# A change to a kernel

A Trainium2 kernel in raw Bass. Each change is traced through the code before it is run; then its result is given, and at the end why.

## The inputs

From the reference program:

~~~python
D_MODEL = 2048
BATCH = 1
SEQ = 256
DEPTH = 1
HEAD_DIM = 64
A_HEADS = 16
A_KV_HEADS = 4
A_WINDOW = 128
A_BLOCK = 128
B_HEADS = 8
B_BLOCK = 256
B_TOPK = 3
B_QCHUNK = 32
C_HEADS = 8
C_LATENT = 128
IDX_HEADS = 8
IDX_DIM = 32
C_TOPK_MAX = 256
C_QCHUNK = 128
REL_BUCKETS = 32
REL_MAX_DIST = 2048
N_ATTN_HEADS = A_HEADS + B_HEADS + C_HEADS
PEER_HEADS = 8
PEER_KEYS = 128
PEER_N = PEER_KEYS * PEER_KEYS
PEER_QDIM = 256
PEER_TOPK = 16
PEER_TCHUNK = 128
EPS = 1e-6
NEG = -1e30
IN_SPLITS = (A_HEADS * HEAD_DIM, A_KV_HEADS * HEAD_DIM, A_KV_HEADS * HEAD_DIM,
             B_HEADS * HEAD_DIM, B_HEADS * HEAD_DIM, B_HEADS * HEAD_DIM,
             C_HEADS * HEAD_DIM, C_LATENT, IDX_HEADS * IDX_DIM, IDX_DIM, IDX_HEADS,
             D_MODEL, D_MODEL, D_MODEL)
IN_COLS = sum(IN_SPLITS)
kernel_name = "hybrid_gated_swa_moba_dsa_peer"
_drawn_inputs = setup_inputs
def setup_inputs(seed: int = 0) -> dict:
    key = jax.random.key(seed)
    ks = jax.random.split(key, 18)
    def nrm(k, shape, scale):
        return jax.random.normal(k, shape, jnp.float32) * scale
    L = DEPTH
    return {
        "x": nrm(ks[0], (BATCH, SEQ, D_MODEL), 1.0),
        "rel_bias": nrm(ks[1], (REL_BUCKETS, N_ATTN_HEADS), 0.5),
        "g_mix": 1.0 + nrm(ks[2], (L, D_MODEL), 0.02),
        "w_in": nrm(ks[3], (L, D_MODEL, IN_COLS), D_MODEL ** -0.5),
        "a_sinks": nrm(ks[4], (L, A_HEADS), 0.5),
        "c_lat_gain": 1.0 + nrm(ks[5], (L, C_LATENT), 0.02),
        "c_w_uk": nrm(ks[6], (L, C_LATENT, C_HEADS, HEAD_DIM), C_LATENT ** -0.5),
        "c_w_uv": nrm(ks[7], (L, C_LATENT, C_HEADS, HEAD_DIM), C_LATENT ** -0.5),
        "w_br_a": nrm(ks[8], (L, A_HEADS * HEAD_DIM, D_MODEL), (A_HEADS * HEAD_DIM) ** -0.5),
        "w_br_b": nrm(ks[9], (L, B_HEADS * HEAD_DIM, D_MODEL), (B_HEADS * HEAD_DIM) ** -0.5),
        "w_br_c": nrm(ks[10], (L, C_HEADS * HEAD_DIM, D_MODEL), (C_HEADS * HEAD_DIM) ** -0.5),
        "w_out": nrm(ks[11], (L, D_MODEL, D_MODEL), D_MODEL ** -0.5),
        "g_ffn": 1.0 + nrm(ks[12], (L, D_MODEL), 0.02),
        "peer_w_q": nrm(ks[13], (L, D_MODEL, PEER_HEADS * PEER_QDIM), D_MODEL ** -0.5),
        "peer_sub_keys": nrm(ks[14], (L, PEER_HEADS, 2, PEER_KEYS, PEER_QDIM // 2), (PEER_QDIM // 2) ** -0.5),
        "peer_u": nrm(ks[15], (L, PEER_N, D_MODEL), D_MODEL ** -0.5),
        "peer_v": nrm(ks[16], (L, PEER_N, D_MODEL), 0.25),
        "g_final": 1.0 + nrm(ks[17], (D_MODEL,), 0.02),
    }
def setup_inputs(seed=0):
    import zlib
    import numpy as np
    out = dict(_drawn_inputs(seed))
    spreads = {}
    factors = {'a_sinks': 23.462, 'c_lat_gain': 5.347, 'g_ffn': 10.319, 'g_final': 7.969}
    for name, (base, spread) in spreads.items():
        noise = np.random.default_rng([zlib.crc32(name.encode()), seed]).standard_normal(out[name].shape)
        drawn = base * np.exp(spread * noise) if base else spread * noise
        out[name] = __import__('jax').numpy.asarray(drawn.astype(out[name].dtype))
    for name, factor in factors.items():
        out[name] = (out[name] * factor).astype(out[name].dtype)
    return out
~~~

## The kernel

This version passes the check below. Parts that the changes do not touch are left out, as marked.

~~~python
import math
from contextlib import ExitStack
import numpy as np
import concourse.bass as bass
from concourse import mybir
F32 = mybir.dt.float32
FR = mybir.dt.float32r
U32 = mybir.dt.uint32
ALU = mybir.AluOpType
ACT = mybir.ActivationFunctionType
AX = mybir.AxisListType
P = 128
T, D = 256, 2048
NT = T // P
NK = D // P
HD = 64
# ... lines 17 to 21 left out
PH, PKEYS, PTOP = 8, 128, 16
EPS = 1e-6
# ... lines 24 to 38 left out
GB = GA + D
GC = GB + D
NRAW, NHL = 4, 2
# ... lines 42 to 45 left out
WIDE = 512
NWIDE = D // WIDE
# ... lines 48 to 55 left out
PICKS = PH * PTOP
GTOK = 4
GROUPS = P // GTOK
NWQ = 4
ACT_GROUP_AT = {(8, 3): 0, (8, 5): 1, (8, 8): 2, (8, 11): 3, (8, 14): 4, (9, 1): 5, (9, 4): 6, (9, 7): 7, (9, 10): 8, (9, 13): 9,
                (10, 1): 10, (10, 4): 11, (10, 7): 12, (10, 10): 13, (10, 13): 14, (11, 1): 15, (11, 3): 16, (11, 6): 17, (11, 9): 18}
DVE_GROUP_AT = {(9, 6): 0, (9, 11): 1, (10, 1): 2, (10, 6): 3, (10, 11): 4, (10, 15): 5, (11, 0): 6, (11, 1): 7, (11, 5): 8,
                (11, 6): 9, (11, 10): 10, (11, 11): 11, (11, 12): 12}
ACT_GROUPS, DVE_GROUPS = len(ACT_GROUP_AT), len(DVE_GROUP_AT)
W_INC = 48
RING = 4
NU = NT * PH
RING_U = 8
N_EARLY = 12
N_LATE = NU - N_EARLY
# ... lines 71 to 79 stand in the diff
def on_pool(u, k):
    return u >= 2 and k in (2, 7, 12) and (u, k) not in ((2, 2), (7, 12), (11, 12))
def quiet(u, k):
    return on_pool(u, k) or on_pool(u, k - 1) or on_pool(u, k - 2)
def dve_dots(u, k):
    return sum(1 for at in EARLY if at <= (u, k) and not on_pool(*at))
def pool_dots(u, k):
    return sum(1 for at in EARLY if at <= (u, k) and on_pool(*at))
EARLY_DOTS = dve_dots(N_EARLY, 0)
def slot_order():
    freed = sorted(range(len(EARLY)), key=lambda n: n + (4.5 if on_pool(*EARLY[n]) else 0))
    slots = list(range(RING_U))
    for n in range(RING_U, len(EARLY)):
        slots.append(slots[freed[n - RING_U]])
    return freed, slots
FREED, SLOT = slot_order()
def pick_plan():
    plan, done = {}, PICK_STEPS
    for u in range(N_EARLY):
        open_at = [k for k in range(PTOP) if (3 <= k < 10 if u == 0 else not quiet(u, k))]
        count = STEPS_BY_UNIT.get(u, 20)
        for n, k in enumerate(open_at):
# ... lines 102 to 107 left out
def bucket_onehots():
# ... lines 109 to 114 left out
    for n, keep in enumerate([(d >= 0) & (d < A_WINDOW), d >= 0]):
        out[np.where(keep, bucket, BUCKETS), n, np.arange(384)] = 1.0
    return out
def build(nc, x, rel_bias, g_mix, w_in, a_sinks, c_lat_gain, c_w_uk, c_w_uv, w_br_a, w_br_b, w_br_c,
# ... lines 119 to 122 left out
    def at(name, kib, shape, dt=F32):
        return nc.alloc_sbuf_tensor_at(name, shape, dt, offset=base + int(kib * K))
    def sem(name):
        return ctx.enter_context(nc.semaphore(name))
    act_hi = at("act_hi", 0, [P, NK, T], FR)
    act_lo = at("act_lo", 16, [P, NK, T], FR)
    w_hi = at("w_hi", 32, [P, NHL, NK, P], FR)
    w_lo = at("w_lo", 48, [P, NHL, NK, P], FR)
# ... lines 131 to 145 left out
    stat = at("stat", 205.0625, [P, 7, 8])
# ... lines 147 to 149 left out
    xin = at("xin", 96, [P, NT, D])
    junk0 = at("junk0", 112, [P, D])
# ... lines 152 to 168 left out
    mg_hi = at("mg_hi", 160, [P, NK * T], FR)
    mg_lo = at("mg_lo", 176, [P, NK * T], FR)
    mtmp = at("mtmp", 192, [P, 2, 3, T])
    msum = at("msum", 198, [P, NRAW, T])
    x1 = at("x1", 96, [P, NT, D])
    subk = at("subk", 112, [P, 2 * PH, P])
    gffn = at("gffn", 120, [P, D])
    junk = at("junk", 144, [P, D])
    wq_raw = at("wq_raw", 0, [P, NWQ, NK, 2 * P])
    ct = at("ct", 0, [P, NT, PKEYS, P])
    u_ring = at("u_ring", 64, [P, RING_U, D])
    h2 = at("h2", 128, [P, NT, D])
    sc = at("sc", 144, [P, NU * 2 * PKEYS])
    h2T = at("h2T", 160, [P, NK, T])
    ones = at("ones", 160, [P, 2, 2, GTOK, PKEYS])
    ones_d = at("ones_d", 144, [P, 2, 2, GTOK, PKEYS])
    qp_st = at("qp_st", 176, [P, 2, T])
    sc_w = at("sc_w", 178, [P, 2, PKEYS])
    sc_r = at("sc_r", 179, [P, 2, PKEYS])
# ... lines 188 to 198 left out
    tp = at("tp", 202.5, [P, PTOP], U32)
    thl = at("thl", 202.5625, [P, 2, PTOP], U32)
    early_dots = at("early_dots", 186, [P, N_EARLY, PTOP])
    late_dots = at("late_dots", 203.125, [P, 2, PTOP])
    dots = [early_dots[:, u] if u < N_EARLY else late_dots[:, u % 2] for u in range(NU)]
    gel = at("gel", 203.25, [P, 2, PTOP])
    coef = at("coef", 203.375, [P, 2, PTOP])
    tsum = at("tsum", 203.625, [P, NU])
    ntop = at("ntop", 203.6875, [P, 1])
    rsum_u = at("rsum_u", 203.75, [P, 1])
    one_col = at("one_col", 203.875, [P, 1])
    one_root = at("one_root", 205.25, [P, 1])
# ... lines 211 to 217 stand in the diff
    v_hi = [at(f"v_hi{i}", kib, [P, D], FR) for i, kib in enumerate(VH_AT)]
    c_hi = [at(f"c_hi{i}", kib, [P, NT, P], FR) for i, kib in enumerate((205.46875, 202.0625))]
# ... lines 220 to 226 stand in the diff
    h2p = [ps[:, 4 * (1 - t):4 * (1 - t) + 4, :].rearrange("p a b -> p (a b)") for t in range(NT)]
    bias_dram = nc.dram_tensor("bias_by_distance", (32, 384), F32, kind="Internal")
    onehot_dram = nc.inline_tensor(bucket_onehots(), name="bucket_onehots").ap()
    bias_d = bias_dram.ap()
    x1_d = nc.dram_tensor("x1_kept", (P, NT, D), F32, kind="Internal").ap()
    bias_full = nc.dram_tensor("bias_by_query", (32, P, T), F32, kind="Internal").ap()
    x_in = [sem(f"x_in{t}") for t in range(NT)]
    const_in = sem("const_in")
    sink_in = sem("sink_in")
    uk_in = sem("uk_in")
    raw_in = [sem(f"raw_in{i}") for i in range(NRAW)]
    wq_in = [sem(f"wq_in{i}") for i in range(NWQ)]
    ident_ok = sem("ident_ok")
    pads_ok = sem("pads_ok")
    relx_ok = sem("relx_ok")
    hi_done = sem("hi_done")
# ... lines 243 to 249 stand in the diff
    rt_ok = sem("rt_ok")
    xn_ok = sem("xn_ok")
    pre_pe = sem("pre_pe")
    pre_ev = sem("pre_ev")
    bias_out = sem("bias_out")
    bias_sk = sem("bias_sk")
    xt_pe = sem("xt_pe")
    xt_hi = sem("xt_hi")
    xt_lo = sem("xt_lo")
    cn_ok = sem("cn_ok")
    turn_pe = sem("turn_pe")
    turn_ev = sem("turn_ev")
# ... lines 262 to 311 left out
    row_in = [sem(f"row_in{i}") for i in range(RING)]
    row_ok = sem("row_ok")
    ch_ok = sem("ch_ok")
# ... lines 315 to 335 left out
    v_in = [sem(f"v_in{i}") for i in range(RING)]
    vh_ok = sem("vh_ok")
    vl_ok = sem("vl_ok")
    acc_ok = sem("acc_ok")
    fin_pe = sem("fin_pe")
    res_in = [sem(f"res_in{t}") for t in range(NT)]
    sum_ok = sem("sum_ok")
    fin_in = sem("fin_in")
    o_ok = sem("o_ok")
# ... lines 345 to 352 left out
    u_tab, v_tab = peer_u[0], peer_v[0]
    def span(start, size):
        return slice(start, start + size) if isinstance(start, int) else bass.ds(start, size)
    def wait(eng, s, value):
        if not isinstance(value, int) or value > 0:
            eng.wait_ge(s, value)
    def gate_on(eng, s, value, passed):
        if isinstance(value, int):
            return wait(eng, s, value)
        eng.wait_ge(s, value)
        eng.sem_inc(passed, 1)
    def row_slot(n):
# ... lines 365 to 370 stand in the diff
        if n < LATE_OPS:
            eng.wait_ge(dot_ok, EARLY_DOTS + n + 1)
        else:
            eng.wait_ge(row_ok, n - LATE_OPS + 1)
    def attention_bodies(eng, body):
        for kind, (first, bodies, _) in LOOPS.items():
            start = 0
            if first == 0:
                body(kind, 0, 0)
                start = 1
            with eng.Fori(start, bodies) as i:
                body(kind, i, i + first)
    def peeled(eng, count, body):
        body(0)
        with eng.Fori(1, count) as i:
# ... lines 386 to 392 left out
    def _(sp):
# ... lines 394 to 399 left out
        for n, c in enumerate(FIRST_COLS):
            wait(sp, lo_done, n - NRAW + 1)
            sp.dma_start(raw[:, n % NRAW], w_in_v[:, :, c:c + P]).then_inc(raw_in[n % NRAW], W_INC)
        def body(kind, i, b):
            qcol = LOOPS[kind][2]
            cols = [2 * P * i + qcol, 2 * P * i + (qcol + P)]
            cols += [2 * P * b + (g + P * par) for par in range(2) for g in (GA, GB, GC)]
            for j, c in enumerate(cols):
# ... lines 408 to 423 left out
        sp.dma_start(gffn[:, :], g_ffn.to_broadcast([P, D])).then_inc(x1_in, 16)
# ... lines 425 to 439 left out
        def load_v(n):
            sp.dma_start(v_raw[n % RING][:, :], v_blocks[n]).then_inc(v_in[n % RING], 16)
# ... lines 442 to 449 left out
        for n in range(RING, PKEYS):
            sp.wait_ge(acc_ok, n - RING + 1)
            load_v(n)
            if n == 2 * V_FEW + RING - 1:
                for t in range(NT):
                    sp.dma_start(x1f[t][:, :], x1_d[:, t, :]).then_inc(res_in[t], 16)
            if n == 3 * V_FEW + RING - 1:
                sp.dma_start(gfin[:, :], g_final.rearrange("(a d) -> a d", a=1).to_broadcast([P, D])).then_inc(fin_in, 16)
        for t in range(NT):
            for h in range(2):
                cols = slice(D // 2 * h, D // 2 * (h + 1))
                sp.wait_ge(o_ok, 2 * t + h + 1)
                sp.dma_start(out_v[:, t, cols], outst[t][:, cols]).then_inc(out_in, 16)
        sp.wait_ge(out_in, 16 * 2 * NT)
    @block.gpsimd
    def _(pool):
# ... lines 466 to 471 left out
        def mask_bias(g):
# ... lines 473 to 476 left out
            nc.gpsimd.tensor_tensor(cbias[:, :, 0:T], bias_st[:, g % 2], m1, ALU.add).then_inc(cb_ok, 1)
            nc.gpsimd.tensor_tensor(cbias[:, :, T:3 * P], bias_st[:, g % 2, :, P:T], m0, ALU.add).then_inc(cb_ok, 1)
# ... lines 479 to 497 left out
        def merge(i):
            for j in range(NRAW):
                m = NRAW * i + j
                wait(pool, m_lo, m - NRAW + 1)
                pool.wait_ge(m_mul, m + 1)
                nc.gpsimd.tensor_tensor(mtmp[:, j % 2, 0], mtmp[:, j % 2, 0], mtmp[:, j % 2, 1], ALU.add).then_inc(m_sum, 1)
                pool.wait_ge(m_sum, 2 * m + 1)
                nc.gpsimd.tensor_tensor(msum[:, j], mtmp[:, j % 2, 0], mtmp[:, j % 2, 2], ALU.add).then_inc(m_sum, 1)
# ... lines 506 to 510 left out
        def products(n):
            pool.wait_ge(u_in[SLOT[n]], u_count(n))
            for c in range(NWIDE):
                if c % 2 == 0:
                    pool.wait_ge(dot_ok, dve_dots(*EARLY[n + 1 + c // 2]))
                cols = u_ring[:, SLOT[n], WIDE * c:WIDE * c + WIDE]
                last = nc.gpsimd.tensor_tensor(cols, cols, h2[:, n // (PTOP * PH), WIDE * c:WIDE * c + WIDE], ALU.mult)
            last.then_inc(prod_ok, 1)
        for n, (u, k) in enumerate(EARLY):
            if k == 0:
                pool.wait_ge(idx_ok, u + 1)
            if n == RING:
                pool.wait_ge(x1_out, 16)
            if u < 2:
                wait(pool, dot_ok, n - RING + 1)
# ... lines 526 to 536 left out
        for n in range(2 * LATE_OPS):
# ... lines 538 to 542 left out
            elif n in (14, 15):
                pool.wait_ge(acc_ok, V_FEW)
            else:
                op_done(pool, n - 2 if n < 14 else n - RING)
            gather(row_ring[row_slot(n)][:, :], u_tab if n < LATE_OPS else v_tab, unit, k).then_inc(row_in[row_slot(n)], 16)
    @block.scalar
    def _(act):
# ... lines 550 to 552 left out
        def high(n0, j):
            wait(act, blk_done, n0 + (j - NHL + 1))
            act.wait_ge(raw_in[j % NRAW], landed(n0, j))
            nc.scalar.activation(w_hi[:, j % NHL], raw[:, j % NRAW], ACT.Copy).then_inc(hi_done, 1)
        def root(q, cols):
            act.wait_ge(ve_ok, q + 1)
            nc.scalar.activation(stat[:, q, 4:4 + cols], stat[:, q, 2:2 + cols], ACT.Sqrt).then_inc(rt_ok, 1)
        for t in range(NT):
            act.wait_ge(x_in[t], 16)
            wait(act, ssq_ok, t)
            nc.scalar.activation(junk0[:, :], xin[:, t], ACT.Square, accum_out=stat[:, t, 0:1]).then_inc(ssq_ok, 1)
# ... lines 564 to 577 left out
        def turned(n):
# ... lines 579 to 581 left out
            if n == 0:
                nc.scalar.activation(clat[:, :, :], rows, ACT.Copy).then_inc(turn_ev, 1)
                act.wait_ge(turn_ev, 1)
                for t in range(NT):
                    i = nc.scalar.activation(junk0[:, P * t:P * t + P], clat[:, t], ACT.Square, accum_out=stat[:, 2, t:t + 1])
                i.then_inc(ssq_ok, 1)
# ... lines 588 to 591 left out
        for n in range(N_FIRST):
# ... lines 593 to 596 left out
            if n in TURNED:
                r = TURNED.index(n)
                wait(act, turn_pe, r - 1)
# ... lines 600 to 633 left out
            if 5 <= n < 11:
                unit = n - 5
                act.wait_ge(lg_pe, unit + 1)
                wait(act, lg_use, unit - 1)
                nc.scalar.activation(relu_st[:, unit % 2], ps[:, S_BANK + unit % 2, :], ACT.Relu, scale=IDX_SCALE).then_inc(lg_ev, 1)
        turned(N_FIRST - 1)
        def body(kind, i, b):
# ... lines 641 to 645 left out
            def queries(par):
                act.wait_ge(blk_done, n0 + (par + 1))
                wait(act, s_done, 2 * b + (par - 1))
                nc.scalar.activation(q_st[0:64, par, 0], ps[0:64, J + par, 0:T], ACT.Copy).then_inc(q_ready, 1)
                nc.scalar.activation(q_st[64:P, par, 1], ps[64:P, J + par, 0:T], ACT.Copy).then_inc(evac_done, 1)
            def exps(par):
                act.wait_ge(nm_ok, 2 * b + (par + 1))
                for hh in range(2):
                    for t in range(NT):
                        cols = slice(T, 3 * P) if t == 0 else slice(0, T)
                        ins = nc.scalar.activation(probs[:, par, hh, cols], probs[:, par, hh, cols], ACT.Exp,
                                                   bias=smax[:, par, 1, t, hh:hh + 1], accum_out=rsum[:, par, t, hh:hh + 1])
# ... lines 658 to 660 left out
            def probs_t(par):
                act.wait_ge(pt_done, 2 * b + (par + 1))
                wait(act, pv_done, 2 * b + par)
# ... lines 664 to 706 left out
        for c in range(NWIDE):
# ... lines 708 to 712 left out
            for t in range(NT):
                wait(act, sq_ok, 2 * c + t - 1)
                last = nc.scalar.activation(junk[:, span(WIDE * (2 * (c % 2) + t), WIDE)], x1[:, t, WIDE * c:WIDE * (c + 1)], ACT.Square,
                                            accum_out=part[:, t, c:c + 1])
# ... lines 717 to 730 left out
        def exps_of(u):
# ... lines 732 to 734 left out
            nc.scalar.activation(cw_all[:, span(PTOP * u, PTOP)], ts[:, :], ACT.Exp, bias=ntop[:, 0:1],
                                 accum_out=tsum[:, u:u + 1]).then_inc(ex_ok, 1)
        def scores_of(u):
# ... lines 738 to 741 left out
            wait(act, top_ok, u)
            nc.scalar.activation(sc_w[:, :, :], sc[:, span(2 * PKEYS * u, 2 * PKEYS)].rearrange("p (s k) -> p s k", s=2),
                                 ACT.Copy).then_inc(sw_ok, 1)
        def squared(u):
            act.wait_ge(dot_ok, dve_dots(u, PTOP) if u < N_EARLY else EARLY_DOTS + PTOP * (u - N_EARLY + 1))
            wait(act, sum_dot, pool_dots(u, PTOP) if u < N_EARLY else 0)
            nc.scalar.activation(gel[:, 0], dots[u], ACT.Square, scale=2.0 * math.sqrt(0.044715)).then_inc(sqd_ok, 1)
# ... lines 749 to 755 left out
        for w in range(2):
            act.wait_ge(hq_pe, 3 + w)
            nc.scalar.activation(sc[:, PKEYS * w:PKEYS * w + PKEYS], ps[:, S_BANK + w, 0:PKEYS], ACT.Copy).then_inc(hq_ev, 1)
# ... lines 759 to 762 left out
        for w in range(2 * PH):
            t0 = 1 if w < 2 else 0
            act.wait_ge(blk_done, N_WQ + w + 1)
            wait(act, s2_pe, w - 1)
            nc.scalar.activation(qp_st[:, w % 2, P * t0:T], ps[:, J + w % 2, P * t0:T], ACT.Copy).then_inc(qp_ev, 1)
            act.wait_ge(s2_pe, w + 1)
            nc.scalar.activation(sc_by_tile[:, t0:NT, PKEYS * w:PKEYS * w + PKEYS],
                                 ps[:, S_BANK + w % 2, PKEYS * t0:2 * PKEYS].rearrange("p (t k) -> p t k", t=NT - t0),
# ... lines 771 to 790 left out
        def sum_of(u, k):
            act.wait_ge(prod_ok, pool_dots(u, k))
            slot = u_ring[:, SLOT[PTOP * u + k]]
            nc.scalar.activation(slot, slot, ACT.Copy, scale=0.5, accum_out=early_dots[:, u, k:k + 1]).then_inc(sum_dot, 1)
        def picks_turned(tile):
# ... lines 796 to 798 left out
            else:
                for half in range(2):
                    rows = slice(HD * half, HD * half + HD)
# ... lines 802 to 804 left out
        def matrices(G):
            act.wait_ge(c_pe, G + 1)
            nc.scalar.activation(ct[:, 0, :, GTOK * G:GTOK * G + GTOK], ps[:, 6 + G % 2].rearrange("p (t i) -> p i t", t=GTOK),
                                 ACT.Copy).then_inc(c_ev, 1)
        def dve_group_out(j):
            act.wait_ge(dc_pe, j + 1)
            tok = GTOK * (ACT_GROUPS + j)
            nc.scalar.activation(ct[:, 0, :, tok:tok + GTOK], ps[:, 4 + j % 2].rearrange("p (t i) -> p i t", t=GTOK),
                                 ACT.Copy).then_inc(dc_ev, 1)
        def one_hots(G):
            wait(act, c_pe, G - 1)
# ... lines 816 to 844 left out
                if step == 7 and u > 3:
                    exps_of(u)
                    if u + 1 < NU:
                        scores_of(u + 1)
            if k in (6, 11) and on_pool(c, k - 4):
                sum_of(c, k - 4)
            if (c, k) in ACT_GROUP_AT:
                one_hots(ACT_GROUP_AT[c, k])
            if DVE_GROUP_AT.get((c, k), 0):
                dve_group_out(DVE_GROUP_AT[c, k] - 1)
        matrices(ACT_GROUPS - 1)
        dve_group_out(DVE_GROUPS - 1)
# ... lines 857 to 864 stand in the diff
        tanh_of(N_EARLY - 1)
        picks_turned(1)
        def late_matrices(g):
            act.wait_ge(c_pe, ACT_GROUPS + g + 1)
            for half in range(2):
                tok = HD * half + GTOK * g
                last = nc.scalar.activation(ct[:, 1, :, tok:tok + GTOK], ps[:, 4 + 2 * (g % 2) + half].rearrange("p (t i) -> p i t", t=GTOK), ACT.Copy)
            last.then_inc(c_ev, 1)
        for g in range(LATE_GROUPS):
            late_matrices(g)
        act.wait_ge(c_ev, ACT_GROUPS + LATE_GROUPS)
        act.wait_ge(dc_ev, DVE_GROUPS)
        for b in range(PKEYS):
            if b >= NHL:
                high_v(b)
            nc.scalar.activation(c_hi[b % NHL][:, :, :], ct[:, :, b], ACT.Copy).then_inc(ch_ok, 1)
            for n in OPS_AT[b - 1] if b else ():
                if n < LATE_OPS and n % PTOP == PTOP - 1:
                    squared(N_EARLY + n // PTOP)
# ... lines 884 to 891 stand in the diff
        def mean_root(q, cols, count, summed=False):
            s = stat[:, q]
            if not summed:
                dve.wait_ge(ssq_ok, SSQ[q])
            nc.vector.tensor_scalar(s[:, 2:2 + cols], s[:, 0:cols], 1.0 / count, EPS, ALU.mult, ALU.add).then_inc(ve_ok, 1)
            dve.wait_ge(rt_ok, q + 1)
            nc.vector.reciprocal(s[:, 6:6 + cols], s[:, 4:4 + cols])
            dve.drain()
            nc.vector.tensor_tensor(s[:, 4:4 + cols], s[:, 6:6 + cols], s[:, 6:6 + cols], ALU.mult)
            dve.drain()
            nc.vector.tensor_tensor(s[:, 4:4 + cols], s[:, 4:4 + cols], s[:, 2:2 + cols], ALU.mult)
            dve.drain()
            nc.vector.tensor_scalar(s[:, 4:4 + cols], s[:, 4:4 + cols], -0.5, 1.5, ALU.mult, ALU.add)
            dve.drain()
            nc.vector.tensor_tensor(s[:, 6:6 + cols], s[:, 6:6 + cols], s[:, 4:4 + cols], ALU.mult)
            dve.drain()
        def low(n0, j):
            dve.wait_ge(hi_done, n0 + (j + 1))
            nc.vector.tensor_tensor(w_lo[:, j % NHL], raw[:, j % NRAW], w_hi[:, j % NHL].bitcast(F32), ALU.subtract).then_inc(lo_done, 1)
# ... lines 911 to 913 left out
        for t in range(NT):
            mean_root(t, 1, D)
            nc.vector.tensor_scalar(xin[:, t], xin[:, t], stat[:, t, 6:7], None, ALU.mult).then_inc(xn_ok, 1)
        low(0, 0)
        for k in range(NK):
            dve.wait_ge(xt_hi, k + 1)
            nc.vector.scalar_tensor_tensor(out=act_lo[:, k], in0=ps[:, 2 + k % 4, 0:T], scalar=gains[:, k:k + 1],
                                           in1=act_hi[:, k].bitcast(F32), op0=ALU.mult, op1=ALU.subtract).then_inc(xt_lo, 1)
        low(0, 1)
        def add_logits(unit):
# ... lines 924 to 926 left out
            for m, h in enumerate(heads):
                src = relu_st[:, unit % 2, width * m:width * m + width]
                if h == 0:
                    last = nc.vector.tensor_scalar(part, src, iw[:, t, h:h + 1], None, ALU.mult)
                else:
                    last = nc.vector.scalar_tensor_tensor(out=part, in0=src, scalar=iw[:, t, h:h + 1], in1=part, op0=ALU.mult, op1=ALU.add)
                if m == len(heads) - 1:
                    last.then_inc(lg_use, 1)
                dve.drain()
        def take8(t):
            part = score[:, 0:T] if t else score[:, T:3 * P]
            nc.vector.max(top8[:, :], part)
            dve.drain()
            nc.vector.match_replace(part, top8[:, :], part, TAKEN)
            dve.drain()
        rounds = [(t, r) for r in range(C_TOPK // 8) for t in range(NT)]
        per_block = {11: rounds[0:3], 12: rounds[3:6], 13: rounds[6:9], 14: rounds[9:12], 15: rounds[12:16]}
        for n in range(N_FIRST):
            if n + 2 <= N_FIRST:
                low(0, n + 2)
            if n == 1:
                mean_root(2, 2, LATENT)
                for t in range(NT):
                    nc.vector.tensor_scalar(clat[:, t], clat[:, t], stat[:, 2, 6 + t:7 + t], None, ALU.mult).then_inc(cn_ok, 1)
# ... lines 951 to 960 left out
        nc.vector.tensor_scalar(dsa_mask[:, :], score[:, :], TAKEN / 2, NEG / SCALE, ALU.is_gt, ALU.mult).then_inc(mask_ok, 1)
        def body(kind, i, b):
            n0 = 8 * b + N_FIRST
            def softmax(par):
# ... lines 965 to 970 left out
                for hh in range(2):
                    for t in range(NT):
                        cols = slice(0, T) if t else slice(T, 3 * P)
                        if kind == "c":
                            bias = cbias[:, hh, cols]
                        else:
                            bias = bias_st[:, par, hh] if t else bias_st[:, par, hh, P:T]
                        last = nc.vector.tensor_tensor_reduce(out=probs[:, par, hh, cols], in0=ps[:, S_BANK + hh, cols], in1=bias,
                                                              scale=SCALE, scalar=TAKEN, op0=ALU.add, op1=ALU.max,
                                                              accum_out=smax[:, par, 0, t, hh:hh + 1])
                last.then_inc(s_read, 1)
                dve.drain()
                if kind == "a":
# ... lines 984 to 986 left out
                    dve.drain()
                last = nc.vector.tensor_scalar(smax[:, par, 1], smax[:, par, 0], -1.0, None, ALU.mult)
                if kind == "a":
                    dve.drain()
                    for t in range(NT):
                        last = nc.vector.tensor_tensor(esink[:, par, t], smax[:, par, 1, t], sinks, ALU.add)
                last.then_inc(nm_ok, 1)
            def outputs(par):
                dve.wait_ge(e_done, 2 * b + (par + 1))
                if kind == "a":
                    nc.vector.tensor_tensor(rsum[:, par], rsum[:, par], esink[:, par], ALU.add)
                    dve.drain()
                nc.vector.reciprocal(rsum[:, par], rsum[:, par])
                dve.drain()
                dve.wait_ge(pv_done, 2 * b + (par + 1))
                wait(dve, ot_done, 2 * b + par)
                nc.vector.tensor_tensor(o_st[:, :, :].rearrange("p t (h d) -> p t h d", h=2),
                                        ps[:, O_BANK, 0:2 * P].rearrange("p (t h d) -> p t h d", t=NT, h=2),
                                        rsum[:, par].unsqueeze(3).to_broadcast([P, NT, 2, HD]), ALU.mult).then_inc(o_done, 1)
# ... lines 1006 to 1019 left out
        for c in range(4):
            dve.wait_ge(y_hi, c + 1)
            nc.vector.tensor_tensor(act_lo[:, 4 * c:4 * c + 4], yT[:, 4 * T * c:4 * T * (c + 1)].rearrange("p (k t) -> p k t", t=T),
                                    act_hi[:, 4 * c:4 * c + 4].bitcast(F32), ALU.subtract).then_inc(y_lo, 1)
        low(N_BR, 1)
        def merge(i):
            for j in range(NRAW):
                m = NRAW * i + j
                dve.wait_ge(blk_done, m + (N_BR + 1))
                wait(dve, m_sum, 2 * m - 2)
                nc.vector.scalar_tensor_tensor(out=mtmp[:, j % 2, 0:2].rearrange("p g t -> p (g t)"), in0=gates[:, span(3 * T * m, 2 * T)],
                                               scalar=1.0, in1=ps[:, J + j % 2, :], op0=ALU.add, op1=ALU.mult)
                nc.vector.scalar_tensor_tensor(out=mtmp[:, j % 2, 2], in0=gates[:, span(3 * T * m + 2 * T, T)], scalar=1.0,
                                               in1=ps[:, S_BANK + j % 2, 0:T], op0=ALU.add, op1=ALU.mult).then_inc(m_mul, 1)
                low(NRAW * i + N_BR, j + 2)
                dve.wait_ge(m_hi, m + 1)
                nc.vector.scalar_tensor_tensor(out=mg_lo[:, span(T * m, T)], in0=msum[:, j], scalar=0.5,
                                               in1=mg_hi[:, span(T * m, T)].bitcast(F32), op0=ALU.mult, op1=ALU.subtract).then_inc(m_lo, 1)
        peeled(dve, NK // NRAW, merge)
        for c in range(NWIDE):
# ... lines 1040 to 1045 left out
            cols = x1[:, :, WIDE * c:WIDE * (c + 1)]
            nc.vector.tensor_tensor(cols, cols, ps[:, 2 * (c % 2):2 * (c % 2) + 2, :], ALU.add).then_inc(x1_ok, 1)
# ... lines 1048 to 1050 left out
        for t in range(NT):
            nc.vector.tensor_reduce(stat[:, 3 + t, 0:1], part[:, t, :], AX.X, ALU.add)
        dve.drain()
        for t in range(NT):
            mean_root(3 + t, 1, D, summed=True)
            nc.vector.scalar_tensor_tensor(out=h2[:, t], in0=x1[:, t], scalar=stat[:, 3 + t, 6:7], in1=gffn[:, :],
                                           op0=ALU.mult, op1=ALU.mult).then_inc(h2_ok, 1)
# ... lines 1058 to 1061 left out
        def pick_step(u, step):
# ... lines 1063 to 1065 left out
            dve.drain()
# ... lines 1067 to 1076 left out
            elif step == 3:
                for s in range(2):
                    nc.vector.max_index(ti[:, s, 8:16], tv[:, s, 8:16], sc_r[:, s])
                wait(dve, ex_ok, u)
                nc.vector.tensor_tensor(cand[:, :, :], tv[:, 0].unsqueeze(2).to_broadcast([P, PTOP, PTOP]),
                                        tv[:, 1].unsqueeze(1).to_broadcast([P, PTOP, PTOP]), ALU.add)
# ... lines 1083 to 1097 left out
            elif step == 10:
                nc.vector.tensor_tensor(pick[:, :, :, :], pick[:, :, :, :], ti[:, :, :].unsqueeze(2).to_broadcast([P, 2, PTOP, PTOP]),
                                        ALU.mult)
            elif step == 11:
                nc.vector.tensor_reduce(key_all[:, :, span(PTOP * u, PTOP)], pick[:, :, :, :], AX.X, ALU.add)
            elif step == 12:
                nc.vector.scalar_tensor_tensor(out=idx_all[:, span(PTOP * u, PTOP)], in0=key_all[:, 0, span(PTOP * u, PTOP)],
                                               scalar=float(PKEYS), in1=key_all[:, 1, span(PTOP * u, PTOP)],
                                               op0=ALU.mult, op1=ALU.add).then_inc(idx_ok, 1)
        def dot(u, k):
            slot = SLOT[PTOP * u + k]
            dve.wait_ge(u_in[slot], u_count(PTOP * u + k))
            nc.vector.tensor_tensor_reduce(out=u_ring[:, slot], in0=u_ring[:, slot], in1=h2p[u // PH], scale=0.5, scalar=0.0,
                                           op0=ALU.mult, op1=ALU.add, accum_out=dots[u][:, k:k + 1]).then_inc(dot_ok, 1)
        def gelu_argument(u):
            par = u % 2
            dve.wait_ge(sqd_ok, u + 1)
            nc.vector.scalar_tensor_tensor(out=gel[:, 0], in0=gel[:, 0], scalar=1.0, in1=dots[u],
                                           op0=ALU.add, op1=ALU.mult).then_inc(arg_ok, 1)
        def coefficients(u):
            par = u % 2
            dve.wait_ge(ex_ok, u + 1)
            nc.vector.reciprocal(rsum_u[:, :], tsum[:, u:u + 1])
            dve.wait_ge(th_ok, u + 1)
            nc.vector.scalar_tensor_tensor(out=coef[:, par], in0=gel[:, 1], scalar=1.0, in1=dots[u], op0=ALU.add, op1=ALU.mult)
            dve.drain()
            w = cw_all[:, span(PTOP * u, PTOP)]
            nc.vector.scalar_tensor_tensor(out=w, in0=w, scalar=rsum_u[:, 0:1], in1=coef[:, par],
                                           op0=ALU.mult, op1=ALU.mult).then_inc(cw_ok, 1)
        def one_hots(keys, rows, tok):
            nc.vector.tensor_tensor(rows, iota_f[:, :].unsqueeze(1).to_broadcast([P, GTOK, P]),
                                    pickT[:, 1, tok:tok + GTOK].unsqueeze(2).to_broadcast([P, GTOK, P]), ALU.is_equal)
            for m in range(GTOK):
                last = nc.vector.tensor_scalar(keys[:, m], iota_f[:, :], pickT[:, 0, tok + m:tok + m + 1],
                                               pickT[:, 2, tok + m:tok + m + 1], ALU.is_equal, ALU.mult)
# ... lines 1133 to 1135 left out
        for c, k in EARLY:
# ... lines 1137 to 1146 left out
            if (c, k) in DVE_GROUP_AT:
                j = DVE_GROUP_AT[c, k]
                dve.wait_ge(pk_ev, 1)
                wait(dve, dc_pe, j - 1)
# ... lines 1151 to 1156 left out
            one_hots(ones[:, 0, g % 2], ones[:, 1, g % 2], GTOK * g).then_inc(late_oh, 1)
        def late_op(n):
            slot, unit, k = row_slot(n), N_EARLY + n // PTOP % N_LATE, n % PTOP
            dve.wait_ge(row_in[slot], 16 * row_count(n))
            if n < LATE_OPS:
                nc.vector.tensor_tensor_reduce(out=row_ring[slot][:, :], in0=row_ring[slot][:, :], in1=h2[:, 1], scale=0.5, scalar=0.0,
                                               op0=ALU.mult, op1=ALU.add, accum_out=dots[unit][:, k:k + 1]).then_inc(dot_ok, 1)
                return
            if n == LATE_OPS:
                dve.wait_ge(res_in[1], 16)
            dve.drain()
            nc.vector.scalar_tensor_tensor(out=x1f[1][:, :], in0=row_ring[slot][:, :], scalar=cw_all[:, PTOP * unit + k:PTOP * unit + k + 1],
# ... lines 1169 to 1175 stand in the diff
                if n < LATE_OPS and n % PTOP == PTOP - 1:
                    coefficients(N_EARLY + n // PTOP)
            for n in OPS_AT[b - 1] if b else ():
                if n < LATE_OPS and n % PTOP == PTOP - 1:
# ... lines 1180 to 1199 stand in the diff
        w_parts, act_parts, mg_parts = (w_hi, w_lo), (act_hi, act_lo), (mg_hi, mg_lo)
        w_wide = [w[:, :, :, :].rearrange("p s (a b) c -> p s a (b c)", b=WIDE // P) for w in w_parts]
        def by_column(out_ap, slot, k0, k1, waits=None):
            for k in range(k0, k1):
                if waits is not None:
                    waits(k)
                for m, (wp, ap) in enumerate(PRODUCTS):
                    last = nc.tensor.matmul(out_ap, w_parts[wp][:, slot, k], act_parts[ap][:, k],
                                            start=(k == k0 and m == 0), stop=(k == k1 - 1 and m == 2))
            return last
        pe.wait_ge(ident_ok, 2)
        pe.wait_ge(const_in, 16 * 4)
# ... lines 1212 to 1216 left out
        for k in range(NK):
            wait(pe, xt_lo, k - 3)
# ... lines 1219 to 1223 left out
        def logits(unit):
            pe.wait_ge(evac_done, 4)
            wait(pe, lg_ev, unit - 1)
            t, heads, width = (0, range(4 * unit, 4 * unit + 4), P) if unit < 2 else (1, range(2 * unit - 4, 2 * unit - 2), T)
            for m, h in enumerate(heads):
# ... lines 1229 to 1231 left out
        def turn(n):
            r = TURNED.index(n)
            pe.wait_ge(evac_done, n + 1)
            wait(pe, turn_ev, r - 1)
# ... lines 1236 to 1240 left out
        for n in range(N_FIRST):
            pe.wait_ge(lo_done, n + 1)
            wait(pe, evac_done, n - 1)
            bank, slot = ps[:, J + n % 2], n % NHL
# ... lines 1245 to 1272 left out
        def body(kind, i, b):
            n0 = 8 * b + N_FIRST
            def weights(j):
                pe.wait_ge(lo_done, n0 + (j + 1))
                pe.wait_ge(evac_done, n0 + (j - 1))
                by_column(ps[:, J + j % 2, 0:T], j % NHL, 0, NK).then_inc(blk_done, 1)
            def scores(par):
                pe.wait_ge(q_ready, 2 * b + (par + 1))
                pe.wait_ge(evac_done, n0 + (par + 1))
                wait(pe, s_read, 2 * b + par)
# ... lines 1283 to 1287 left out
            def turn_probs(par):
                pe.wait_ge(e_done, 2 * b + (par + 1))
                wait(pe, pt_ev, 2 * b + par)
# ... lines 1291 to 1294 left out
            def values(par):
                pe.wait_ge(pt_ev, 2 * b + (par + 1))
                wait(pe, o_done, 2 * b + par)
# ... lines 1298 to 1304 left out
            def turn_outs(par):
                pe.wait_ge(o_done, 2 * b + (par + 1))
                wait(pe, y_ev, 2 * b + par)
# ... lines 1308 to 1328 left out
        def merge(i):
            for j in range(NRAW):
                pe.wait_ge(lo_done, NRAW * i + (N_BR + j + 1))
                wait(pe, m_mul, NRAW * i + (j - 1))
# ... lines 1333 to 1335 left out
                by_column(ps[:, J + j % 2, 0:T], j % NHL, 0, 8, waits)
                by_column(ps[:, J + j % 2, T:2 * T], j % NHL, 8, 12, waits)
                by_column(ps[:, S_BANK + j % 2, 0:T], j % NHL, 12, NK, waits).then_inc(blk_done, 1)
        peeled(pe, NK // NRAW, merge)
        pe.wait_ge(m_mul, NK)
        for c in range(NWIDE):
            wait(pe, x1_ok, c - 1)
            for j in range(NRAW):
# ... lines 1344 to 1346 left out
                for t in range(NT):
                    for kk in range(NRAW):
                        k = NRAW * j + kk
                        for m, (wp, ap) in enumerate(PRODUCTS):
                            last = nc.tensor.matmul(ps[:, 2 * (c % 2) + t, :], mg_parts[ap][:, T * k + P * t:T * k + P * t + P],
                                                    w_wide[wp][:, j % NHL, kk], start=(k == 0 and m == 0), stop=(k == NK - 1 and m == 2))
# ... lines 1353 to 1360 left out
        def turn_h2(t):
            pe.wait_ge(h2_ok, t + 1)
            for kg in range(4):
                wait(pe, ht_ev, 4 * t + kg - 3)
# ... lines 1365 to 1368 left out
        def query_block(w, cols):
            for k in range(NK):
                last = nc.tensor.matmul(ps[:, J + w % 2, cols], wq_raw[:, w // 2 % NWQ, k, P * (w % 2):P * (w % 2) + P], h2T[:, k, cols], start=(k == 0), stop=(k == NK - 1))
# ... lines 1372 to 1377 left out
        for j in range(2):
            pe.wait_ge(wq_in[0], 16)
            query_block(j, slice(0, P)).then_inc(hq_pe, 1)
# ... lines 1381 to 1385 left out
        for j in range(2):
            query_block(j, slice(P, T)).then_inc(blk_done, 1)
# ... lines 1388 to 1391 left out
        for w in range(2, 2 * PH):
            pe.wait_ge(wq_in[w // 2 % NWQ], 16 * (w // 2 // NWQ + 1))
            pe.wait_ge(qp_ev, w - 1)
            query_block(w, slice(0, T)).then_inc(blk_done, 1)
# ... lines 1396 to 1401 left out
        def turn_picks(tile):
            pe.wait_ge(cw_ok, N_EARLY if tile else PH)
            for half in range(tile + 1):
                cols = slice(PICKS * tile - HD * half, PICKS * (tile + 1) - HD * half)
                for m, src in enumerate((key_all[:, 0, cols], key_all[:, 1, cols], cw_all[:, cols])):
                    last = nc.tensor.transpose(ps[:, 5 - 2 * tile - half, P * m:P * m + P], src, ident[:, :])
            last.then_inc(pk_pe, 1)
        def matrices(G):
            pe.wait_ge(oh_ok, G + 1)
            wait(pe, c_ev, G - 1)
            for m in range(GTOK):
                last = nc.tensor.matmul(ps[:, 6 + G % 2, PKEYS * m:PKEYS * m + PKEYS], ones[:, 1, G % 2, m], ones[:, 0, G % 2, m], start=True, stop=True)
            last.then_inc(c_pe, 1)
        def dve_matrices(j):
            pe.wait_ge(od_ok, j + 1)
            wait(pe, dc_ev, j - 1)
            for m in range(GTOK):
                last = nc.tensor.matmul(ps[:, 4 + j % 2, PKEYS * m:PKEYS * m + PKEYS], ones_d[:, 1, j % 2, m], ones_d[:, 0, j % 2, m], start=True, stop=True)
            last.then_inc(dc_pe, 1)
        def late_matrices(g, par):
            pe.wait_ge(late_oh, g + 1)
            pe.wait_ge(c_ev, ACT_GROUPS + g - 1)
            for m in range(GTOK):
                for half in range(2):
                    rows = slice(HD * half, HD * half + HD)
                    last = nc.tensor.matmul(ps[:, 4 + 2 * par + half, PKEYS * m:PKEYS * m + PKEYS], ones[rows, 1, par, m], ones[rows, 0, par, m],
                                            start=True, stop=True)
            last.then_inc(c_pe, 1)
        turn_picks(0)
        pe.wait_ge(pk_ev, 1)
        for at_dot in EARLY[PTOP * PH:]:
            if at_dot in DVE_GROUP_AT:
                dve_matrices(DVE_GROUP_AT[at_dot])
            if at_dot in ACT_GROUP_AT:
                matrices(ACT_GROUP_AT[at_dot])
        turn_picks(1)
        pe.wait_ge(dc_ev, DVE_GROUPS)
        for g in range(LATE_GROUPS):
# ... lines 1440 to 1447 stand in the diff
                    for c in range(4):
                        for m, (vp, cp) in enumerate(PRODUCTS):
# ... lines 1450 to 1463 stand in the diff
    import numpy as _np
    import concourse.bacc as _bacc
    from concourse import mybir as _mybir
    from concourse.bass_utils import run_bass_kernel_spmd as _run
    nc = _bacc.Bacc("TRN2", target_bir_lowering=False, num_devices=1)
    arrays, args = {}, []
    for name in _INS:
        a = _np.ascontiguousarray(inputs[name])
        arrays[f"in_{name}"] = a
        args.append(nc.dram_tensor(f"in_{name}", a.shape, _mybir.dt.from_np(a.dtype), kind="ExternalInput").ap())
    args.append(nc.dram_tensor("out_0", (1, T, D), F32, kind="ExternalOutput").ap())
    build(nc, *args)
    r = _run(nc, [arrays], core_ids=[0])
    return r.results[0]["out_0"]
~~~

## The check

Each version is built for the chip and then run in the instruction-level simulator with its race detector on. The run must end, and the outputs must be finite and agree with the reference within bounds. A version can fail by a data race, a semaphore race, a deadlock, NaN or inf, wrong values, a read of memory that it has not written, or a refusal by the build. The simulator fills memory that was never written with NaN and refuses most reads of bytes that still belong to an earlier tile. The race detector takes semaphore waits and drains, with what follows from them, as order. Queue order serves between TensorE's matmuls and transposes, except in the row-tile case below; on another engine it does not order a compute instruction's write after an earlier compute instruction's read, whatever the distance. It also counts as data races, when nothing orders them, two engines on one PSUM bank and 32-partition quadrant, reads included; two matmuls from different row tiles of one tiling mode into one bank and quadrant; and two Pool instructions in which different Q7 cores both read or both write the same 16 partitions, the cores being counted from each operand's start partition. A wait on an engine's compute instruction covers its earlier compute instructions. Most reads of SBUF or PSUM bytes last written under another tensor's name are refused, padding included.

## Change 1, to the kernel above

~~~diff
--- before.py
+++ after.py
@@ -71,9 +71,9 @@
 LATE_GROUPS = PTOP * (N_EARLY - PH) // GTOK
 LATE_OPS = N_LATE * PTOP
 V_FEW = 16
-OPS_AT = {b: [] for b in range(PKEYS + 1)}
+OPS_AT = {b: [] for b in range(PKEYS)}
 for n in range(2 * LATE_OPS):
-    b = n + n // 3 if n < 12 else min(n + 4, PKEYS)
+    b = n + n // 3 if n < 12 else n + 4 - max(n - LATE_OPS, 0) // 10
     OPS_AT[b].append(n)
 EARLY = [(u, k) for u in range(N_EARLY) for k in range(PTOP)]
 STEPS_BY_UNIT = {0: 13, 1: 16, 8: 16, 9: 16, 10: 14, 11: 0}
@@ -211,7 +211,7 @@
     part = at("part", 205.4375, [P, NT, NWIDE])
     pickT = at("pickT", 205.46875, [P, 3, P])
     iota_f = at("iota_f", 206.96875, [P, P])
-    ROW_AT, V_AT, VH_AT = (128, 168, 0, 64), (176, 192, 184, 160), (144, 152)
+    ROW_AT, V_AT, VH_AT = (128, 168, 0, 64), (176, 192, 184, 160), (144, 152, 80, 24)
     row_ring = [at(f"row_ring{i}", kib, [P, D]) for i, kib in enumerate(ROW_AT)]
     v_raw = [at(f"v_raw{i}", kib, [P, D]) for i, kib in enumerate(V_AT)]
     v_lo = [at(f"v_lo{i}", kib, [P, D], FR) for i, kib in enumerate(V_AT)]
@@ -220,7 +220,7 @@
     c_lo = [at(f"c_lo{i}", kib, [P, NT, P], FR) for i, kib in enumerate((206.46875, 204))]
     x1f = [at(f"x1f{t}", kib, [P, D]) for t, kib in enumerate((72, 8))]
     gfin = at("gfin", 16, [P, D])
-    outst = [at(f"outst{t}", kib, [P, D]) for t, kib in enumerate((80, 24))]
+    outst = [at(f"outst{t}", kib, [P, D]) for t, kib in enumerate((128, 168))]
     ps = ctx.enter_context(nc.psum_tensor("ps", [P, 8, 512], F32))
     J, S_BANK, O_BANK, T_BANK, PT_BANK = 0, 2, 4, 5, 6
     SK_BANK = 4
@@ -243,7 +243,7 @@
     lo_done = sem("lo_done")
     blk_done = sem("blk_done")
     evac_done = sem("evac_done")
-    SSQ = {0: 1, 1: 2, 2: 3, 5: 4, 6: 5}
+    SSQ = {0: 1, 1: 2, 2: 3, 5: 5, 6: 7}
     sq_ok = sem("sq_ok")
     ssq_ok = sem("ssq_ok")
     ve_ok = sem("ve_ok")
@@ -365,6 +365,8 @@
         return n % 2 if n < 12 else n % RING
     def u_count(n):
         return 16 * sum(1 for m in range(n + 1) if SLOT[m] == SLOT[n])
+    def hi_slot(b):
+        return b % NHL if b < PKEYS // 2 else b % RING
     def row_count(n):
         return sum(1 for m in range(n + 1) if row_slot(m) == row_slot(n))
     def op_done(eng, n):
@@ -857,8 +859,8 @@
         act.wait_ge(dc_pe, DVE_GROUPS)
         def high_v(b):
             act.wait_ge(v_in[b % RING], 16 * (b // RING + 1))
-            wait(act, acc_ok, b - 1)
-            nc.scalar.activation(v_hi[b % NHL][:, :], v_raw[b % RING][:, :], ACT.Copy).then_inc(vh_ok, 1)
+            wait(act, acc_ok, b - 1 if b < PKEYS // 2 + NHL else max(b - RING + 1, PKEYS // 2))
+            nc.scalar.activation(v_hi[hi_slot(b)][:, :], v_raw[b % RING][:, :], ACT.Copy).then_inc(vh_ok, 1)
         for b in range(NHL):
             high_v(b)
         squared(N_EARLY - 1)
@@ -884,8 +886,10 @@
                     tanh_of(N_EARLY + n // PTOP)
         nc.scalar.activation(one_root[:, :], one_col[:, :], ACT.Sqrt)
         for t in range(NT):
-            act.wait_ge(sum_ok, t + 1)
-            nc.scalar.activation(outst[t][:, :], x1f[t][:, :], ACT.Square, accum_out=stat[:, 5 + t, 0:1]).then_inc(ssq_ok, 1)
+            for h in range(2):
+                cols = slice(D // 2 * h, D // 2 * (h + 1))
+                act.wait_ge(sum_ok, 2 * t + h + 1)
+                nc.scalar.activation(outst[t][:, cols], x1f[t][:, cols], ACT.Square, accum_out=stat[:, 5 + t, h:h + 1]).then_inc(ssq_ok, 1)
             root(5 + t, 1)
     @block.vector
     def _(dve):
@@ -1169,7 +1173,7 @@
                                            in1=x1f[1][:, :], op0=ALU.mult, op1=ALU.add).then_inc(row_ok, 1)
         for b in range(PKEYS):
             dve.wait_ge(vh_ok, b + 1)
-            nc.vector.tensor_tensor(v_lo[b % RING][:, :], v_raw[b % RING][:, :], v_hi[b % NHL][:, :].bitcast(F32), ALU.subtract)
+            nc.vector.tensor_tensor(v_lo[b % RING][:, :], v_raw[b % RING][:, :], v_hi[hi_slot(b)][:, :].bitcast(F32), ALU.subtract)
             dve.wait_ge(ch_ok, b + 1)
             nc.vector.tensor_tensor(c_lo[b % NHL][:, :, :], ct[:, :, b], c_hi[b % NHL][:, :, :].bitcast(F32), ALU.subtract).then_inc(vl_ok, 1)
             for n in OPS_AT[b - 2] if b > 1 else ():
@@ -1180,20 +1184,47 @@
                     gelu_argument(N_EARLY + n // PTOP)
             for n in OPS_AT[b]:
                 late_op(n)
-        for n in OPS_AT[PKEYS]:
-            late_op(n)
         dve.wait_ge(res_in[0], 16)
         dve.wait_ge(fin_in, 16)
         dve.drain()
-        for t in range(NT):
-            dve.wait_ge(fin_pe, t + 1)
-            nc.vector.tensor_tensor(x1f[t][:, :], x1f[t][:, :], ps[:, 4 * t:4 * t + 4, :].rearrange("p a b -> p (a b)"), ALU.add).then_inc(sum_ok, 1)
-        for t in range(NT):
-            mean_root(5 + t, 1, D)
-            for h in range(2):
-                cols = slice(D // 2 * h, D // 2 * (h + 1))
-                nc.vector.scalar_tensor_tensor(out=outst[t][:, cols], in0=x1f[t][:, cols], scalar=stat[:, 5 + t, 6:7], in1=gfin[:, cols],
-                                               op0=ALU.mult, op1=ALU.mult).then_inc(o_ok, 1)
+        def add_half(t, h):
+            cols = slice(D // 2 * h, D // 2 * (h + 1))
+            dve.wait_ge(fin_pe, 2 * t + h + 1)
+            nc.vector.tensor_tensor(x1f[t][:, cols], x1f[t][:, cols], ps[:, 4 * t + 2 * h:4 * t + 2 * h + 2, :].rearrange("p a b -> p (a b)"),
+                                    ALU.add).then_inc(sum_ok, 1)
+        def mean_square(t):
+            s = stat[:, 5 + t]
+            dve.wait_ge(ssq_ok, SSQ[5 + t])
+            nc.vector.tensor_scalar(s[:, 3:4], s[:, 0:1], s[:, 1:2], 1.0 / D, ALU.add, ALU.mult)
+            dve.drain()
+            nc.vector.tensor_scalar(s[:, 2:3], s[:, 3:4], EPS, None, ALU.add).then_inc(ve_ok, 1)
+        def inverse_root(t):
+            s = stat[:, 5 + t]
+            dve.wait_ge(rt_ok, 6 + t)
+            nc.vector.reciprocal(s[:, 6:7], s[:, 4:5])
+            dve.drain()
+            nc.vector.scalar_tensor_tensor(out=s[:, 4:5], in0=s[:, 6:7], scalar=s[:, 6:7], in1=s[:, 2:3], op0=ALU.mult, op1=ALU.mult)
+            dve.drain()
+            nc.vector.tensor_scalar(s[:, 4:5], s[:, 4:5], -0.5, 1.5, ALU.mult, ALU.add)
+            dve.drain()
+            nc.vector.tensor_tensor(s[:, 6:7], s[:, 6:7], s[:, 4:5], ALU.mult)
+            dve.drain()
+        def out_half(t, h):
+            cols = slice(D // 2 * h, D // 2 * (h + 1))
+            nc.vector.scalar_tensor_tensor(out=outst[t][:, cols], in0=x1f[t][:, cols], scalar=stat[:, 5 + t, 6:7], in1=gfin[:, cols],
+                                           op0=ALU.mult, op1=ALU.mult).then_inc(o_ok, 1)
+        add_half(0, 0)
+        add_half(0, 1)
+        add_half(1, 0)
+        mean_square(0)
+        add_half(1, 1)
+        inverse_root(0)
+        out_half(0, 0)
+        mean_square(1)
+        out_half(0, 1)
+        inverse_root(1)
+        out_half(1, 0)
+        out_half(1, 1)
     @block.tensor
     def _(pe):
         PRODUCTS = ((0, 0), (0, 1), (1, 0))
@@ -1440,8 +1471,7 @@
             late_matrices(g, g % 2)
         pe.wait_ge(c_ev, ACT_GROUPS + LATE_GROUPS)
         v_parts, c_parts = (v_hi, v_lo), (c_hi, c_lo)
-        v_slots = (NHL, RING)
-        def add_block(i, first=False, final=False):
+        def add_block(i, v_slots, first=False, final=False):
             for j in range(RING):
                 pe.wait_ge(vl_ok, RING * i + (j + 1))
                 for t in range(NT):
@@ -1450,14 +1480,16 @@
                             last = nc.tensor.matmul(ps[:, 4 * t + c, :], c_parts[cp][j % NHL][:, t],
                                                     v_parts[vp][j % v_slots[vp]][:, WIDE * c:WIDE * c + WIDE],
                                                     start=(first and j == 0 and m == 0), stop=(final and j == RING - 1 and m == 2))
-                    if final and j == RING - 1:
-                        last.then_inc(fin_pe, 1)
+                        if final and j == RING - 1 and c % 2:
+                            last.then_inc(fin_pe, 1)
                 if not (final and j == RING - 1):
                     last.then_inc(acc_ok, 1)
-        add_block(0, first=True)
-        with pe.Fori(1, PKEYS // RING - 1) as i:
-            add_block(i)
-        add_block(PKEYS // RING - 1, final=True)
+        add_block(0, (NHL, RING), first=True)
+        with pe.Fori(1, PKEYS // RING // 2) as i:
+            add_block(i, (NHL, RING))
+        with pe.Fori(PKEYS // RING // 2, PKEYS // RING - 1) as i:
+            add_block(i, (RING, RING))
+        add_block(PKEYS // RING - 1, (RING, RING), final=True)
 _INS = ["x", "rel_bias", "g_mix", "w_in", "a_sinks", "c_lat_gain", "c_w_uk", "c_w_uv", "w_br_a", "w_br_b", "w_br_c",
         "w_out", "g_ffn", "peer_w_q", "peer_sub_keys", "peer_u", "peer_v", "g_final"]
 def kernel(**inputs):
~~~

### Trace

1. The hunks, in order.
- `OPS_AT` loses key 128, and late ops are packed more tightly.
- `VH_AT` gains 80 and 24, so `v_hi` has four slots.
- `outst` moves to 128 and 168 KiB.
- `SSQ[5]` and `SSQ[6]` become 5 and 7.
- `hi_slot` is new: `b % 2` below 64, then `b % 4`.
- `high_v` relaxes its `acc_ok` wait from b = 66.
- ACT squares the final rows by halves (`sum_ok`, `ssq_ok`, `stat`).
- The DVE v_lo line uses `hi_slot(b)`.
- The DVE tail is rewritten with `add_half`, `mean_square`, `inverse_root` and `out_half`.
- PE `add_block` takes `v_slots`, increments `fin_pe` per half, and splits its loop in two.

2. `OPS_AT`. LATE_OPS = 4 * 16 = 64, so n runs 0..127. n = 11 gives b = 14, n = 12 gives 16, n = 64 gives 68, n = 73 gives 77, n = 74 gives 78 - 1 = 77, and n = 127 gives 131 - 6 = 125. Every key exists and the order is monotone. Is a coefficient used before it is made? Op 63 is at b = 67, so `coefficients(15)` comes at b = 69. Unit 15 is first used by n = 112, at b = 112. Unit 12's coefficients (op 15, b = 19) come at b = 21, before b = 68. The order holds.

3. New `v_hi` slots against `ct`. `ct` has 512 B per b, with tile 1 at 64 KiB. The range 80..88 is tile 1, b 32..47, and 24..32 is tile 0, b 48..63. The first writes are b = 66 (slot 2) and b = 67 (slot 3), both after `acc_ok >= 64`. That count means PE finished blocks 0..63, each behind `vl_ok`, which follows DVE's read of `ct[:, :, b]` and its `ch_ok` wait. `x1f` (72..80, 8..16) and `gfin` (16..24) do not touch these ranges. The bytes are free by then.

4. Slot reuse of `v_hi`. The wait is b - 1 for b < 66, else `max(b - 3, 64)`.
- b = 64: slot 0, wait 63, last user block 62, done at 63.
- b = 65: slot 1, wait 64, last user block 63, done at 64.
- b = 68: slot 0, wait 65, last user block 64, done at 65.
- b = 127: slot 3, wait 124, last user block 123, done at 124.

PE reads `j % 2` for i = 1..15 (b up to 63) and `j % 4` from i = 16 (b = 64), the same as `hi_slot`. `v_hi` is sound for all 128 blocks.

5. The `high_v` wait also stood in front of another write in the same ACT loop: `nc.scalar.activation(c_hi[b % NHL][:, :, :], ct[:, :, b], ACT.Copy).then_inc(ch_ok, 1)`. `c_hi` still has two buffers (205.46875 and 202.0625), and PE reads `c_parts[cp][j % NHL]`. Does some wait still hold block b's copy until block b - 2 is consumed? Before the change, `acc_ok >= b - 1` said exactly that. Now:
- b = 65: wait 64, c_hi[1] last used by block 63, finished at 64. Ordered.
- b = 66: wait `max(63, 64)` = 64, c_hi[0] last used by block 64, whose matmuls finish at `acc_ok` = 65. One short.
- b = 68: wait 65, last user block 66, finished at 67. Two short.
- b = 127: wait 124, last user block 125, finished at 126.

6. Could another path order b = 66? `high_v(66)` waits `v_in[2] >= 16 * 17`. SP's load 66 waits `acc_ok >= 63`, which is weaker. The printed loop goes straight from `high_v(b)` to the copy. The `squared` call after it waits on `dot_ok`, and DVE dots wait on `row_in`. Pool's gathers wait on `acc_ok` only for n = 14 and 15 (value 16), and after those on `op_done`. None carries block 64's completion. So ACT may write c_hi[0] while PE streams block 64's weights from it.

7. The DVE reader of c_hi[0]: block 64's `c_lo` subtraction reads it and raises `vl_ok` to 65. ACT's knowledge through `acc_ok` = 64 reaches only `vl_ok` = 64. No ACT wait covers the read, so ACT's write at b = 66 is unordered with it as well.

8. `c_lo` is in the same position. DVE writes `c_lo[b % NHL]` after `vh_ok >= b + 1` and `ch_ok >= b + 1`. At b = 66 both chains bring `acc_ok` >= 64 only, while PE may still read c_lo[0] for block 64. `v_lo` itself has four slots: DVE's v_lo for 66 follows `v_in`, whose load waited for block 62. That one is ordered.

9. PE tail. In the last block `c % 2` increments `fin_pe` after c = 1 and c = 3 for each t, four in all. `add_half(t, h)` waits `2t + h + 1` and reads banks 4t + 2h and the next, already complete, while PE is in other banks. `acc_ok` ends at 127, and the greatest visible waits are 124. Nothing hangs here.

10. Statistics tail. `ssq_ok` is 3 after the first phase, then 5 and 7. ACT writes columns 0 and 1, and `mean_square` adds them, scales by 1/D, drains, then adds EPS into column 2. `ve_ok` reaches 6 and 7, matching `root(5)` and `root(6)`; `rt_ok` 6 and 7 match too. `inverse_root` drains between its dependent steps and after the last. `[P, 1]` scalars are legal on VectorE.

11. `outst` at 128 and 168 KiB covers row_ring 0 and 1. The last late op is at b = 125, and DVE drains before `add_half`. ACT's Square waits `sum_ok`, so the old readers are finished. `out_half` overwrites the Square output only after that tile's `ssq_ok` wait. This part is in order.

12. Weighing. Buffer placement, slot maps and tail counts agree. The relaxed wait suits the four-deep `v_hi` but removes the only order protecting the two-deep `c_hi` and `c_lo`. From b = 66 the ACT write of c_hi[0] is unordered with PE's block 64 read and DVE's read. The detector goes by waits, so the missing order shows whatever the timing, and no earlier build fault or hang was found. Wrong sums could follow from the same overlap, but the race is expected to be met first.

Verdict before the run: it fails with a data race (chance of passing: 4 in 100).

### Result

The version failed with a data race.

~~~text
RaceCondition: Single-core race (core 0)
WRITE(c_hi0_150) without proper synchronization with prior op READ(c_hi0_150) which is DVE instruction #1630, but this WRITE is only synchronized with DVE instructions through #1626.
Prior Instruction I-7122 : DVE TensorTensor wait:S[ch_ok]>=65 out=[dt.float32r@c_lo0_152_set:[[256, 128], [1, 256]]] in=[dt.float32@ct_99_set+8192:[[32768, 128], [16384, 2], [1, 128]], dt.float32@c_hi0_150_set:[[256, 128], [1, 256]]] op=AluOpType.subtract  update:S[vl_ok]++1
Current Instruction I-4416 : ACT Activation out=[dt.float32r@c_hi0_150_set:[[256, 128], [1, 256]]] in=[dt.float32@ct_99_set+8448:[[32768, 128], [16384, 2], [1, 128]], 0, 1, 0] func=ActivationFunctionType.Copy  update:S[ch_ok]++1
~~~

## Trying a fix

Steps 5 and 7 found this fault: I-4416 (`ct` offset 8448, b = 66) writes `c_hi0` unordered with I-7122's read (offset 8192, block 64). The copy itself needs `acc_ok >= b - 1`; step 8's `c_lo` inherits it through `ch_ok`. `high_v` stays relaxed.

~~~diff
--- before.py
+++ after.py
@@ -880,4 +880,5 @@
             if b >= NHL:
                 high_v(b)
+            wait(act, acc_ok, b - 1)
             nc.scalar.activation(c_hi[b % NHL][:, :, :], ct[:, :, b], ACT.Copy).then_inc(ch_ok, 1)
             for n in OPS_AT[b - 1] if b else ():
~~~

At b = 66 the copy waits for 65, so PE has consumed block 64 and DVE has finished its subtraction. The largest wait is 126, below the final 127. No cycle appears: block b - 2 needs only earlier copies, and the kernel before the change waited for the same counts just before them. No space is added. The remaining risk is a second fault in the rewritten tail, which the race hid. Chance of passing: 88 in 100.

The patched version passed the check.

The run confirms the cause, though nothing was run on a chip: with the copy's own wait the race is gone, and no fault appeared in the tail. The patch cures. It gives up some lead in `v_hi`: `high_v(b + 1)` now stands behind the copy's `b - 1`, from b = 66 one more than its own `max(b - 2, 64)`. The rest of the change stays. The printed code shows no further place to mend.

## Why change 1 failed

A wait for reuse has to fit the shallowest of the buffers written behind it whose reuse no other wait orders. The Copy into `c_hi` had no reuse wait of its own; it relied on `high_v(b)` in front of it, whose old `acc_ok >= b - 1` suited two buffers. The new count suits four.

The Trainium skill's overview page says engines run in parallel and unsynchronised access to the same memory is a real hazard. A chip could thus compute with block 66's coefficients in block 64 (not run).

The trace in hindsight. The forecast of a data race was right. Step 5 decided it, and step 7 names the pair that the detector reported. Step 6's claim that Pool's gathers wait on `acc_ok` only for n = 14 and 15 rests partly on a left-out part of that loop; the result settles that no such path ordered DVE's read. Step 8's second exposure, `c_lo` with two buffers, is real in the code though the message does not name it; the patched version orders it too, since DVE writes `c_lo` behind `ch_ok`. The patched version keeps the `OPS_AT`, `v_hi` and tail code of steps 2 to 4 and 9 to 11, and the check raised nothing there.

To carry over. When a semaphore wait is relaxed, as here because one ring grew deeper, list every later access on that engine, and on engines downstream, that relied on the old count, and check that the new count or another wait still orders each; where a buffer is reused, count at that buffer's own depth.
